# A change to a kernel

A Trainium2 kernel in Tile for eight cores. Each change is traced through the code before it is run; then its result is given, and at the end why.

## The inputs

From the reference program:

~~~python
D_MODEL = 1024
BATCH = 1
SEQ = 1024
DEPTH = 1
DEC_BATCH = 1
DEC_SEQ = 256
PAST_LEN = 128
D_CONV = D_MODEL
CONV_WIDTH = 3
D_MLSTM = D_MODEL
N_MLSTM_HEADS = 4
HEAD_DIM = D_MLSTM // N_MLSTM_HEADS
CHUNK = 128
N_GATE_SLOTS = 4
D_IN = 4 * D_CONV + 5 * D_MLSTM + N_GATE_SLOTS * N_MLSTM_HEADS + 2 * D_MODEL
EPS = 1e-6
NEG_BIG = -1e30
kernel_name = "hybrid_conv_mlstm_bidir_encoder"
_drawn_inputs = setup_float32
def setup_float32(seed: int = 0) -> dict:
    key = jax.random.key(0)
    ks = jax.random.split(key, 20)
    f32 = jnp.float32
    D = D_MODEL
    nrm = lambda k, shape, s: jax.random.normal(k, shape, f32) * s
    forget_base = 3.0 + jnp.linspace(0.0, 3.0, N_MLSTM_HEADS, dtype=f32)
    b_gates = jnp.stack([
        nrm(ks[0], (DEPTH, N_MLSTM_HEADS), 0.1),
        forget_base + nrm(ks[1], (DEPTH, N_MLSTM_HEADS), 0.1),
        nrm(ks[2], (DEPTH, N_MLSTM_HEADS), 0.1),
        forget_base + nrm(ks[3], (DEPTH, N_MLSTM_HEADS), 0.1),
    ], axis=1)
    return {
        "x_prompt": nrm(ks[4], (BATCH, SEQ, D), 1.0),
        "x_sample": nrm(ks[5], (DEC_BATCH, DEC_SEQ, D), 1.0),
        "c_prompt": nrm(ks[6], (BATCH, D), 1.0),
        "c_sample": nrm(ks[7], (DEC_BATCH, D), 1.0),
        "w_ada": nrm(ks[8], (DEPTH, D, 3 * D), 0.1 * D ** -0.5),
        "b_ada": nrm(ks[9], (DEPTH, 3 * D), 0.02),
        "norm_g": 1.0 + nrm(ks[10], (DEPTH, D), 0.02),
        "w_in": nrm(ks[11], (DEPTH, D, D_IN), D ** -0.5),
        "b_gates": b_gates,
        "conv_w": nrm(ks[12], (DEPTH, CONV_WIDTH, D_CONV), CONV_WIDTH ** -0.5),
        "conv_b": nrm(ks[13], (DEPTH, D_CONV), 0.02),
        "mh_norm_g": 1.0 + nrm(ks[14], (DEPTH, D_MLSTM), 0.02),
        "w_proj_conv": nrm(ks[15], (DEPTH, D_CONV, D), D_CONV ** -0.5),
        "w_proj_mlstm": nrm(ks[16], (DEPTH, D_MLSTM, D), D_MLSTM ** -0.5),
        "w_out": nrm(ks[17], (DEPTH, D, D), D ** -0.5),
        "final_norm_g": 1.0 + nrm(ks[18], (D,), 0.02),
    }
def setup_float32(seed=0):
    import zlib
    import numpy as np
    out = dict(_drawn_inputs(seed))
    spreads = {}
    factors = {'b_ada': 6.929,
     'norm_g': 8.0,
     'b_gates': 4.101,
     'conv_b': 172.109,
     'mh_norm_g': 200.0,
     'w_proj_mlstm': 3.117,
     'final_norm_g': 22.149}
    for name, (base, spread) in spreads.items():
        noise = np.random.default_rng([zlib.crc32(name.encode()), seed]).standard_normal(out[name].shape)
        drawn = base * np.exp(spread * noise) if base else spread * noise
        out[name] = jnp.asarray(drawn.astype(out[name].dtype))
    for name, factor in factors.items():
        out[name] = (out[name] * factor).astype(out[name].dtype)
    return out
def setup_inputs():
    return {k: jnp.asarray(v).astype(jnp.bfloat16) for k, v in setup_float32(0).items()}
~~~

## The kernel

This version passes the check below. Parts that the changes do not touch are left out, as marked.

~~~python
import numpy as np
import concourse.bass as bass
import concourse.tile as tile
from concourse import mybir
from concourse.replica_groups import get_cc_xor_peer_info
BF = mybir.dt.bfloat16
F16 = mybir.dt.float16
F32 = mybir.dt.float32
ALU = mybir.AluOpType
ACT = mybir.ActivationFunctionType
AX = mybir.AxisListType
EPS = 1e-6
NEG = -1.0e30
NCH = 14
G8 = [list(range(8))]
ALLAX = ("core_a", "core_b", "hbm")
def input_shard_spec():
    return {
        "w_ada": (None, None, ALLAX),
        "b_ada": (None, ALLAX),
    }
def _tables():
# ... lines 23 to 32 left out
    for p in range(8):
# ... lines 34 to 36 left out
        core[p, :, 3] = 16.0 * (1 - p // 4)
    return const, ident.astype(np.float16), sel, core
def kernel(tc, ins, outs):
    nc = tc.nc
# ... lines 41 to 45 left out
    V, S, PE, GP, SP = nc.vector, nc.scalar, nc.tensor, nc.gpsimd, nc.sync
    x_p, x_s = ins["x_prompt"], ins["x_sample"]
    w_in = ins["w_in"]
    COL = dict(cb=0, cc=1024, cx=2048, cz=3072, q=4096, k=5120, v=6144, o=7168, mz=8192)
    GPRE, GMERGE = 9216, 9232
# ... lines 51 to 54 left out
    ):
        def pmm(shape, dt=F32, name="mm"):
            return ps.tile(shape, dt, tag="mm", bufs=6, name=name)
        def ptr(shape, dt=F32, name="tr"):
            return ps.tile(shape, dt, tag="tr", bufs=2, name=name)
        ET = mybir.EngineType
        order = tc.manual_schedule(engines={ET.PE, ET.DVE, ET.Activation, ET.SP, ET.Pool})
        order.__enter__()
        wada = sb.tile([128, 8, 384], BF, name="wada", tag="wadagm")
        cT = sb.tile([128, 2, 8], BF, name="cT")
        S.dma_start(out=cT[:, 0, :], in_=ins["c_prompt"][0, :].rearrange("(p j) -> p j", j=8))
        S.dma_start(out=cT[:, 1, :], in_=ins["c_sample"][0, :].rearrange("(p j) -> p j", j=8))
        S.preload_act_table_set("natural_log_exp_and_others")
        badar = sb.tile([1, 384], BF, name="badar")
        SP.dma_start(out=badar[:], in_=ins["b_ada"][:, :])
        ng8 = sb.tile([8, 128], BF, name="ng8")
        SP.dma_start(out=ng8[:], in_=ins["norm_g"][0, :].rearrange("(i p) -> i p", p=128))
        SP.dma_start(out=wada[:], in_=ins["w_ada"][0].rearrange("(p j) c -> p j c", j=8))
        identh = sb.tile([128, 128], F16, name="identh")
        SP.dma_start(out=identh[:], in_=identh_d[:, :])
        def pvec(name, src, n, dt=BF):
            t_ = sb.tile([128, n], dt, name=name)
            GP.dma_start(out=t_[:], in_=src)
            return t_
        wg16 = sb.tile([128, 8, 16], BF, name="wg16")
        GP.dma_start(out=wg16[:], in_=w_in[0, :, GPRE:GPRE + 16].rearrange("(k p) c -> p k c", p=128))
        bg = sb.tile([128, 16], BF, name="bg")
        GP.dma_start(out=bg[:], in_=ins["b_gates"].rearrange("o a b -> o (a b)").to_broadcast([128, 16]))
        pid = nc.partition_id()
        hh = pid % 4
        rr = pid // 4
        wvg = sb.tile([128, 8, 260], BF, name="wvg", tag="wch", bufs=NCH)
        xt = []
        for tb in range(5):
            if tb == 4:
                S.dma_start(out=wvg[:, :, 0:256], in_=w_in[0, :, bass.ds(hh * 256 + COL["v"], 256)].rearrange("(k p) c -> p k c", p=128))
            t_ = sb.tile([128, 1024], BF, name=f"x{tb}", tag=f"x{tb}")
            src = x_p[0, bass.ds(rr * 512 + tb * 128, 128), :] if tb < 4 else x_s[0, bass.ds(rr * 128, 128), :]
            S.dma_start(out=t_[:], in_=src)
            xt.append(t_)
        ss = sb.tile([128, 6], F32, name="ss")
        V.memset(ss[:], 1024.0)
        epsc = sb.tile([128, 1], F32, name="epsc")
        V.memset(epsc[:], EPS)
        vt = sb.tile([128, 5, 257], BF, name="vt")
        V.memset(vt[:, :, 256:257], 1.0)
        onesf = sb.tile([128, 128], F32, name="onesf")
        V.memset(onesf[:], 1.0)
        onesr = sb.tile([2, 1], F32, name="onesr")
        V.memset(onesr[:], 1.0)
        onesb = sb.tile([128, 1], BF, name="onesb")
        V.memset(onesb[:], 1.0)
        onesr2 = sb.tile([1, 2], BF, name="onesr2")
        V.memset(onesr2[:], 1.0)
        identb = sb.tile([128, 128], BF, name="identb")
        V.tensor_copy(out=identb[:], in_=identh[:])
        ngb = sb.tile([128, 8], F32, name="ngb")
        hv = V.partition_id() % 4
        pmod = ptr([128, 3, 2], name="pmod")
        png = ptr([128, 8], name="png")
        PE.matmul(png[:], lhsT=ng8[:], rhs=identb[0:8, 0:8], start=True, stop=True)
        V.tensor_copy(out=ngb[:], in_=png[:])
        for i in range(3):
            for j in range(8):
                PE.matmul(pmod[:, i, :], lhsT=wada[:, j, i * 128:(i + 1) * 128], rhs=cT[:, :, j], start=(j == 0), stop=False)
            PE.matmul(pmod[:, i, :], lhsT=badar[:, i * 128:(i + 1) * 128], rhs=onesr2[:], start=False, stop=True)
        mymod = sb.tile([128, 6], F32, name="mymod")
        modi = V.tensor_copy(out=mymod[:].rearrange("p (i c) -> p i c", c=2), in_=pmod[:])
        allmod = sb.tile([128, 8, 6], F32, name="allmod")
# ... lines 124 to 126 left out
        def gated(eng, out, in_):
            i_ = eng.dma_start(out=out, in_=in_)
            tc.add_manual_dep(i_.ins, modi.ins.name, mybir.DependencyInfo(mybir.DependencyClass.Sync, mybir.DependencyReason.DATA), reason="after the modulation send")
            return i_
        def wchunk(name):
            return sb.tile([128, 8, 260], BF, name=name, tag="wch", bufs=NCH)
        def wload(name, src, gate_=False):
            t_ = wchunk(name)
            (gated if gate_ else SP.dma_start)(*((SP,) if gate_ else ()), out=t_[:, :, 0:256], in_=src.rearrange("(k p) c -> p k c", p=128))
            return t_
        def wcols(name, off):
            return wload(name, w_in[0, :, bass.ds(hh * 256 + off, 256)], True)
        wkk = wcols("wk", COL["k"])
        xh = sb.tile([2, 1024], BF, name="xh", tag="xhs")
        gated(SP, xh[0:1, :], x_p[0, bass.ds(512 - rr, 1), :])
        gated(SP, xh[1:2, :], x_s[0, bass.ds(128 - rr, 1), :])
        const = sb.tile([128, 640], F32, name="const")
        gated(SP, const[:], const_d[:, :])
        identf = const[:, 0:128]
        ident2 = identf[0:2, 0:2]
        wq = wcols("wq", COL["q"])
        sel = sb.tile([2, 256], F32, name="sel")
        gated(SP, sel[:], sel_d[:, :])
        u01 = sb.tile([128, 4], F32, name="u01")
        gated(SP, u01[:], core_d[bass.ds(pid, 1), :, :].rearrange("o p c -> (o p) c"))
        wmz = wcols("wmz", COL["mz"])
        wo = wcols("wo", COL["o"])
        wcc = wcols("wcc", COL["cc"])
        wcx = wcols("wcx", COL["cx"])
        wcb = wcols("wcb", COL["cb"])
        wcz = wcols("wcz", COL["cz"])
        cw = sb.tile([128, 2, 3], BF, name="cw")
        for i in range(3):
            gated(GP, cw[:, :, i], ins["conv_w"][0, i, bass.ds(hh * 256, 256)].rearrange("(b p) -> p b", p=128))
        cbias = sb.tile([128, 2], BF, name="cbias")
        gated(GP, cbias[:], ins["conv_b"][0, bass.ds(hh * 256, 256)].rearrange("(b p) -> p b", p=128))
        mhg = sb.tile([128, 2], BF, name="mhg")
        gated(GP, mhg[:], ins["mh_norm_g"][0, bass.ds(hh * 256, 256)].rearrange("(b p) -> p b", p=128))
        fgc = sb.tile([128, 8], BF, name="fgc")
        gated(GP, fgc[:], ins["final_norm_g"].rearrange("(i p) -> p i", p=128))
        wm = [wload(f"wm{i}", w_in[0, :, GMERGE + 256 * i:GMERGE + 256 * (i + 1)]) for i in range(8)]
        wpm = [wload(f"wpm{i}", ins["w_proj_mlstm"][0, :, 256 * i:256 * (i + 1)]) for i in range(4)]
        wpc = [wload(f"wpc{i}", ins["w_proj_conv"][0, :, 256 * i:256 * (i + 1)]) for i in range(4)]
        wou = [wload(f"wou{i}", ins["w_out"][0, :, 256 * i:256 * (i + 1)]) for i in range(4)]
        mhalf = sb.tile([128, 5], F32, name="mhalf")
        GP.memset(mhalf[:], -0.5)
        rstd = sb.tile([128, 6], F32, name="rstd")
        sqj = sb.tile([128, 1024], BF, name="sqj", tag="sqj")
        sqv = sb.tile([128, 1024], BF, name="sqv", tag="u")
        xn = [None] * 6
        hT = sb.tile([128, 8, 642], F16, name="hT")
        warm = pmm([128, 384], name="warm")
        ptp = [pmm([128, 2, 512], F16, name="ptp") for _ in range(4)]
        pts = [ptr([128, 4, 128], F16, name="pts") for _ in range(2)]
        def sumsq(tb, on_v):
            np_ = 128 if tb < 5 else 2
            xx = xt[tb] if tb < 5 else xh
            if on_v:
                return V.scalar_tensor_tensor(out=sqv[0:np_, :], in0=xx[:], scalar=1.0, in1=xx[:], op0=ALU.mult, op1=ALU.mult, accum_out=ss[0:np_, tb:tb + 1])
            return S.activation(out=sqj[0:np_, :], in_=xx[:], func=ACT.Square, accum_out=ss[0:np_, tb:tb + 1])
        def rstds(g0, g1):
            S.activation(out=rstd[:, g0:g1], in_=ss[:, g0:g1], func=ACT.Ln, scale=1.0 / 1024, bias=epsc[:, 0:1])
            S.activation(out=rstd[:, g0:g1], in_=rstd[:, g0:g1], func=ACT.Exp, scale=-0.5)
        def normed(tb, dst, on_v=True):
            np_ = 128 if tb < 5 else 2
            xx = xt[tb] if tb < 5 else xh
            xn[tb] = xx[:].bitcast(F16)
            if on_v:
                V.tensor_scalar(out=xn[tb], in0=xx[:], scalar1=rstd[0:np_, tb:tb + 1], scalar2=None, op0=ALU.mult)
            else:
                S.activation(out=xn[tb], in_=xx[:], func=ACT.Copy, scale=rstd[0:np_, tb:tb + 1])
            if dst is not None:
                turned(tb, dst)
        def turned(tb, dst):
            np_ = 128 if tb < 5 else 2
            for k in range(8):
                PE.transpose(dst(tb, k), xn[tb][:, k * 128:(k + 1) * 128], identh[0:np_, 0:np_])
        def warmup(n):
            for _ in range(n):
                PE.matmul(warm[:], lhsT=identb[:], rhs=wada[:, 0, :], start=True, stop=True)
        dstp = lambda tb_, k: ptp[k // 2][:, k % 2, tb_ * 128:(tb_ + 1) * 128]
        warmup(8)
        sumsq(0, False)
        sumsq(1, False)
        sumsq(2, True)
        rstds(0, 2)
        sumsq(3, False)
        normed(0, dstp)
        normed(1, dstp)
        rstds(2, 4)
        sumsq(4, False)
        rstds(4, 5)
        V.tensor_copy(out=wvg[:, :, 256:260], in_=wg16[:].rearrange("p k (s h) -> p k s h", h=4)[:, :, :, bass.ds(hv, 1)].rearrange("p k s o -> p k (s o)"))
        bg4 = sb.tile([128, 4], F32, name="bg4")
        V.tensor_copy(out=bg4[:], in_=bg[:].rearrange("p (s h) -> p s h", h=4)[:, :, bass.ds(hv, 1)].rearrange("p s o -> p (s o)"))
        modv = allmod[:].rearrange("p r (i c) -> p (r i) c", c=2)
        gs = sb.tile([128, 2, 8], F32, name="gs")
        for c in range(2):
            V.scalar_tensor_tensor(out=gs[:, c, :], in0=modv[:, 8:16, c], scalar=1.0, in1=ngb[:], op0=ALU.add, op1=ALU.mult)
        shp = modv[:, 0:8, :]
        def evict(c, k, a, b, src, on_v):
            if on_v:
                V.tensor_scalar(out=hT[:, k, a:b], in0=src, scalar1=gs[:, c, k:k + 1], scalar2=shp[:, k, c:c + 1], op0=ALU.mult, op1=ALU.add)
            else:
                S.activation(out=hT[:, k, a:b], in_=src, func=ACT.Identity, scale=gs[:, c, k:k + 1], bias=shp[:, k, c:c + 1])
        normed(2, dstp)
        normed(3, dstp)
        KORD = (0, 6, 1, 7, 2, 5, 3, 4)
        for k in KORD:
            evict(0, k, 0, 512, ptp[k // 2][:, k % 2, :], k < 5)
            if k == 1:
                normed(4, None)
        pvs = [pmm([128, 260], name="pv") for _ in range(2)]
        for k in KORD:
            for tb in range(2):
                PE.matmul(pvs[tb][:], lhsT=hT[:, k, tb * 128:(tb + 1) * 128], rhs=wvg[:, k, :], start=(k == KORD[0]), stop=(k == KORD[-1]))
            if k == 7:
                turned(4, lambda tb_, k_: pts[k_ // 4][:, k_ % 4, :])
        xoT = sb.tile([128, 8, 160], F16, name="xoT")
        for k2 in range(4):
            V.tensor_copy(out=xoT[:, 2 * k2:2 * k2 + 2, 0:128], in_=ptp[k2][:, :, bass.ds(hv * 128, 128)])
        for k in range(8):
            evict(1, k, 512, 640, pts[k // 4][:, k % 4, :], k < 4)
        for k4 in range(2):
            V.tensor_copy(out=xoT[:, 4 * k4:4 * k4 + 4, 128:160], in_=pts[k4][:, :, bass.ds(hv * 32, 32)])
        gate = sb.tile([128, 2, 8], F32, name="gate")
        V.tensor_copy(out=gate[:].rearrange("p c k -> p k c"), in_=modv[:, 16:24, :])
        hown = sb.tile([128, 8, 160], F16, name="hown")
        gph = GP.partition_id() % 4
        rown = sb.tile([128, 2], F32, name="rown")
        GP.tensor_copy(out=rown[:, 0:1], in_=rstd[:, bass.ds(gph, 1)])
        GP.tensor_copy(out=rown[:, 1:2], in_=rstd[:, 4:5])
        rhl = sb.tile([128, 2, 2], BF, name="rhl")
        GP.tensor_copy(out=rhl[:, 0, :], in_=rown[:])
        GP.tensor_tensor(out=rhl[:, 1, :], in0=rown[:], in1=rhl[:, 0, :], op=ALU.subtract)
        GP.tensor_copy(out=hown[:, :, 0:128], in_=hT[:, :, bass.ds(gph * 128, 128)])
        GP.tensor_copy(out=hown[:, :, 128:160], in_=hT[:, :, bass.ds(gph * 32 + 512, 32)])
        ghalf = sb.tile([128, 2, 8], F32, name="ghalf")
        V.tensor_scalar(out=ghalf[:], in0=gate[:], scalar1=0.5, scalar2=None, op0=ALU.mult)
        order.__exit__(None, None, None)
        order = tc.manual_schedule(engines={ET.PE})
        order.__enter__()
        cwf = sb.tile([128, 2, 3], F32, name="cwf")
        GP.tensor_scalar(out=cwf[:], in0=cw[:], scalar1=0.5, scalar2=None, op0=ALU.mult)
        cbf = sb.tile([128, 2], F32, name="cbf")
        GP.tensor_scalar(out=cbf[:], in0=cbias[:], scalar1=0.5, scalar2=None, op0=ALU.mult)
        mhf = sb.tile([128, 2], F32, name="mhf")
        GP.tensor_scalar(out=mhf[:], in0=mhg[:], scalar1=0.25, scalar2=None, op0=ALU.mult)
        fgf = sb.tile([128, 8], F32, name="fgf")
        GP.tensor_copy(out=fgf[:], in_=fgc[:])
        gt = sb.tile([128, 5, 4], F32, name="gt")
        for tb in range(5):
            if tb > 1:
                pv = pmm([128, 260], name="pv")
                for k in range(8):
                    PE.matmul(pv[:], lhsT=hT[:, k, tb * 128:(tb + 1) * 128], rhs=wvg[:, k, :], start=(k == 0), stop=(k == 7))
            else:
                pv = pvs[tb]
            S.activation(out=vt[:, tb, 0:256], in_=pv[:, 0:256], func=ACT.Copy)
            V.tensor_tensor(out=gt[:, tb, :], in0=pv[:, 256:260], in1=bg4[:], op=ALU.add)
        lf2 = sb.tile([128, 5, 2], F32, name="lf2")
        i2 = sb.tile([128, 5, 2], F32, name="i2")
        g4 = gt[:].rearrange("p t (d s) -> p t d s", s=2)
        V.tensor_copy(out=i2[:], in_=g4[:, :, :, 0])
        nab = wk.tile([128, 5, 2], F32, name="nab")
        fpre = wk.tile([128, 5, 2], F32, name="fpre")
        V.tensor_copy(out=fpre[:], in_=g4[:, :, :, 1])
        V.scalar_tensor_tensor(out=nab[:], in0=fpre[:], scalar=-1.0, in1=fpre[:], op0=ALU.mult, op1=ALU.min)
        S.activation(out=nab[:], in_=nab[:], func=ACT.Exp)
        S.activation(out=nab[:], in_=nab[:], func=ACT.Ln, bias=1.0)
        V.scalar_tensor_tensor(out=lf2[:], in0=fpre[:], scalar=0.0, in1=nab[:], op0=ALU.min, op1=ALU.subtract)
        def proj_T(w_, blk, a, b, p_):
            for k in range(8):
                PE.matmul(p_[:, 0:b - a], lhsT=w_[:, k, blk * 128:(blk + 1) * 128], rhs=hT[:, k, a:b], start=(k == 0), stop=(k == 7))
        CH = ((0, 320), (320, 640))
        zm = sb.tile([128, 2, 640], BF, name="zm", tag="x4")
        NST = 2 * 2 * 257 + 2
        NTS, T0S = (48, 64, 48), (0, 48, 112)
        mystate = sb.tile([128, NST], F16, name="mystate")
        pst_t = sb.tile([128, NST], F16, name="pst_t")
        yc = sb.tile([128, 4, 2, 160], BF, name="yc")
        ym = sb.tile([128, 4, 2, 160], BF, name="ym")
        yck = sb.tile([128, 4, 2, 160], BF, name="yck")
        ymk = sb.tile([128, 4, 2, 160], BF, name="ymk")
        oalls = [[sb.tile([n_, 4, 1024], BF, name=f"oall{i}_{q}") for q in range(2)] for i, n_ in enumerate((128, 64))]
        ccm = tc.collective(replica_groups=G8, shared_outs=[t_[:] for t_ in (pst_t, yck, ymk, *oalls[0], *oalls[1])], sems=9)
        cc = ccm.__enter__()
        def peer_of(core, x, node):
            return get_cc_xor_peer_info(core, x, node_id_4=node)
        def exchange(sem, sends, dst):
            for arm in tc.SwitchCoreId(engines=[ET.Pool], n=128):
                rank = arm.logical % 8
                total = 0
                for x, o_, i_ in sends:
                    peer = peer_of(arm.logical, x, arm.node_id_4)
                    o_ = o_(rank) if callable(o_) else o_
                    i_ = i_(rank ^ x) if callable(i_) else i_
                    cc.remote_dma(o_, i_, remote_sem=cc.sems[sem], pid=peer.peer_pid, routing_id=peer.peer_routing_id, dma_engine_mask=peer.peer_dma_mask)
                    total += peer_of(arm.logical ^ x, x, arm.node_id_4).peer_dma_mask.bit_count()
                cc.wait_inc(cc.sems[sem], total, acquire=[dst[:]])
        def gates_block(blk, mid=None):
            for a, b in CH:
                pz = pmm([128, 320], name="pz")
                proj_T(wmz, blk, a, b, pz)
                if mid is not None and a == 0:
                    mid()
                tz = wk.tile([128, 320], F32, name="tz", tag="tz")
                S.activation(out=tz[:], in_=pz[:], func=ACT.Tanh, scale=0.5)
                V.scalar_tensor_tensor(out=tz[:], in0=tz[:], scalar=1.0, in1=pz[:], op0=ALU.add, op1=ALU.mult)
                po = pmm([128, 320], name="po")
                proj_T(wo, blk, a, b, po)
                to = wk.tile([128, 320], F32, name="to", tag="yb")
                S.activation(out=to[:], in_=po[:], func=ACT.Tanh, scale=0.5)
                V.scalar_tensor_tensor(out=zm[:, blk, a:b], in0=to[:], scalar=1.0, in1=tz[:], op0=ALU.add, op1=ALU.mult)
        def conv_u(blk, mid=None):
            u = sb.tile([128, 644], BF, name=f"u{blk}", tag="u")
            for a, b in ((0, 321), (321, 642)):
                pc = pmm([128, 321], name="pc")
                proj_T(wcc, blk, a, b, pc)
                ccs = wk.tile([128, 321], F32, name="ccs")
                S.activation(out=ccs[:], in_=pc[:], func=ACT.Copy)
                if mid is not None:
                    mid(0 if a == 0 else 2)
                px = pmm([128, 321], name="px")
                proj_T(wcx, blk, a, b, px)
                if mid is not None:
# ... lines 353 to 355 left out
                else:
                    V.tensor_tensor(out=u[:, 322:513], in0=ccs[:, 0:191], in1=px[:, 0:191], op=ALU.mult)
                    V.tensor_tensor(out=u[:, 515:643], in0=ccs[:, 191:319], in1=px[:, 191:319], op=ALU.mult)
                    hv2 = wk.tile([128, 2], F32, name="hv2")
                    V.tensor_tensor(out=hv2[:], in0=ccs[:, 319:321], in1=px[:, 319:321], op=ALU.mult)
                    GP.tensor_scalar(out=u[:, 0:514:513], in0=u01[:, 0:2], scalar1=hv2[:, 0:1], scalar2=None, op0=ALU.mult)
                    GP.tensor_scalar(out=u[:, 514:644:129], in0=u01[:, 0:2], scalar1=hv2[:, 1:2], scalar2=None, op0=ALU.mult)
            y = sb.tile([128, 642], BF, name=f"yconv{blk}")
            V.tensor_scalar(out=y[:], in0=u[:, 0:642], scalar1=cwf[:, blk, 0:1], scalar2=cbf[:, blk:blk + 1], op0=ALU.mult, op1=ALU.add)
            for i in (1, 2):
                t_ = wk.tile([128, 642], BF, name="yt")
                V.tensor_scalar(out=t_[:], in0=u[:, i:i + 642], scalar1=cwf[:, blk, i:i + 1], scalar2=None, op0=ALU.mult)
                V.tensor_tensor(out=y[:], in0=y[:], in1=t_[:], op=ALU.add)
            return y
        def conv_y(blk, y, mid=None):
            for n_, (a, b, ya) in enumerate(((0, 512, 0), (512, 640, 514))):
                if mid is not None and n_:
                    mid(0)
                n = b - a
                pb = pmm([128, 512], name="pb")
                proj_T(wcb, blk, a, b, pb)
                yb = wk.tile([128, 512], F32, name="yb", tag="yb")
                V.tensor_tensor(out=yb[:, 0:n], in0=y[:, ya:ya + n], in1=pb[:, 0:n], op=ALU.mult)
                pz = pmm([128, 512], name="pcz")
                proj_T(wcz, blk, a, b, pz)
                tz = wk.tile([128, 512], F32, name="tcz", tag="tz")
                S.activation(out=tz[:, 0:n], in_=pz[:, 0:n], func=ACT.Tanh, scale=0.5)
                V.scalar_tensor_tensor(out=tz[:, 0:n], in0=tz[:, 0:n], scalar=1.0, in1=pz[:, 0:n], op0=ALU.add, op1=ALU.mult)
                dst = yc[:, :, blk, 0:128] if a == 0 else yc[:, :, blk, 128:160]
                V.tensor_tensor(out=dst, in0=yb[:, 0:n].rearrange("p (h t) -> p h t", h=4), in1=tz[:, 0:n].rearrange("p (h t) -> p h t", h=4), op=ALU.mult)
        kT = sb.tile([128, 2, 640], F16, name="kT")
        qT = sb.tile([128, 2, 640], F16, name="qT")
        ib = sb.tile([128, 5, 2], F32, name="ib")
        bcol = sb.tile([128, 5, 2], F32, name="bcol")
        mcol = sb.tile([128, 5, 2], F32, name="mcol")
        bL = sb.tile([128, 2, 2], F32, name="bL")
        Gd = [sb.tile([2, 640], F32, name=f"Gd{d}") for d in range(2)]
        Gbc = [sb.tile([128, 640], F32, name=f"Gbc{d}", tag=f"x{2+d}") for d in range(2)]
        g_d = nc.dram_tensor("g_rows", [2, 640], F32, kind="Internal")
        E_ = sb.tile([2, 2, 2], F32, name="E_")
        SEQ = ((0, 512), (512, 640))
        def halo():
            pth = ptr([128, 8, 2], F16, name="pth")
            i_ = sumsq(5, False)
            tc.add_manual_dep(i_.ins, lastq.ins.name, mybir.DependencyInfo(mybir.DependencyClass.Sync, mybir.DependencyReason.DATA), reason="behind the q projection")
            rstds(5, 6)
            normed(5, lambda tb_, k: pth[:, k, :])
            for c in range(2):
                hal = wk.tile([128, 8], F32, name="hal")
                V.tensor_tensor(out=hal[:], in0=pth[:, :, c], in1=gs[:, c, :], op=ALU.mult)
                V.tensor_tensor(out=hT[:, :, 640 + c], in0=hal[:], in1=shp[:, :, c], op=ALU.add)
        def cums():
            lfd = lf2[:].rearrange("p t d -> p d t")
            pb = ptr([128, 2, 5], name="pb")
            for d in range(2):
                PE.matmul(pb[:, d, :], lhsT=const[:, 384 + 128 * d:512 + 128 * d], rhs=lfd[:, d, :], start=True, stop=True)
            pT = ptr([128, 2, 5], name="pT")
            PE.matmul(pT[:], lhsT=onesf[:], rhs=lfd, start=True, stop=True)
            cum = sb.tile([128, 2, 5], F32, name="cum")
            for d in range(2):
                o_, r_ = cum[:, d, 0:4], pT[:, d, 0:4]
                if d:
                    o_, r_ = o_[:, ::-1], r_[:, ::-1]
                V.tensor_tensor_scan(out=o_, data0=onesf[:, 0:4], data1=r_, initial=0.0, op0=ALU.mult, op1=ALU.add)
            V.tensor_copy(out=cum[:, :, 4], in_=pT[:, :, 4])
            exc = sb.tile([128, 2, 5], F32, name="exc")
            V.tensor_tensor(out=exc[:], in0=cum[:], in1=pT[:], op=ALU.subtract)
            bv = bcol[:].rearrange("p t d -> p d t")
            V.tensor_tensor(out=bv, in0=exc[:], in1=pb[:], op=ALU.add)
            V.tensor_tensor(out=ib[:], in0=i2[:], in1=bcol[:], op=ALU.subtract)
            for d in range(2):
                V.tensor_copy(out=bL[:, 0, d:d + 1], in_=cum[:, d, 3 * (1 - d):3 * (1 - d) + 1])
            V.tensor_copy(out=bL[:, 1, :], in_=cum[:, :, 4])
        def rows():
            for si, (a, b) in enumerate(SEQ):
                pr = ptr([2, b - a], name=f"prow{si}")
                for tb in ((0, 1, 2, 3), (4,))[si]:
                    PE.transpose(pr[:, tb % 4 * 128:tb % 4 * 128 + 128], ib[:, tb, :], identf)
                for d in range(2):
                    o_, r_ = Gd[d][:, a:b], pr[:]
                    if d:
                        o_, r_ = o_[:, ::-1], r_[:, ::-1]
                    V.tensor_tensor_scan(out=o_, data0=onesr[:].to_broadcast([2, b - a]), data1=r_, initial=NEG, op0=ALU.mult, op1=ALU.max)
            for d in range(2):
                e_ = Gd[0][:, 511:640:128] if d == 0 else Gd[1][:, 0:513:512]
                V.tensor_scalar(out=E_[:, :, d], in0=e_, scalar1=sel[:, 128 * d:128 * d + 1], scalar2=None, op0=ALU.mult)
            for d in range(2):
                GP.dma_start(out=g_d[d:d + 1, :], in_=Gd[d][d:d + 1, :])
            for d in range(2):
                GP.dma_start(out=Gbc[d][:], in_=g_d[d:d + 1, :].to_broadcast([128, 640]))
        mEb = sb.tile([128, 2], BF, name="mEb")
        wst = sb.tile([128, 5], F32, name="wst")
        def endm():
            pE = ptr([128, 2, 2], name="pE")
            PE.matmul(pE[:], lhsT=onesf[0:2, :], rhs=E_[:].rearrange("p s d -> p (s d)"), start=True, stop=True)
            mE = sb.tile([128, 2, 2], F32, name="mE")
            V.tensor_tensor(out=mE[:], in0=pE[:], in1=bL[:], op=ALU.add)
            V.tensor_tensor(out=mE[:], in0=mE[:], in1=bL[:], op=ALU.max)
            mEs = sb.tile([128, 2], F32, name="mEs")
            V.tensor_scalar(out=mEs[:], in0=mE[:, :, 0], scalar1=u01[:, 1:2], scalar2=None, op0=ALU.mult)
            V.scalar_tensor_tensor(out=mEs[:], in0=mE[:, :, 1], scalar=u01[:, 0:1], in1=mEs[:], op0=ALU.mult, op1=ALU.add)
            V.tensor_copy(out=mEb[:], in_=mEs[:])
            bLs = sb.tile([128, 2], F32, name="bLs")
            V.tensor_scalar(out=bLs[:], in0=bL[:, :, 0], scalar1=u01[:, 1:2], scalar2=None, op0=ALU.mult)
            V.scalar_tensor_tensor(out=bLs[:], in0=bL[:, :, 1], scalar=u01[:, 0:1], in1=bLs[:], op0=ALU.mult, op1=ALU.add)
            V.tensor_tensor(out=bLs[:], in0=bLs[:], in1=mEb[:], op=ALU.subtract)
            ibs = sb.tile([128, 5], F32, name="ibs")
            V.tensor_scalar(out=ibs[:], in0=ib[:, :, 0], scalar1=u01[:, 1:2], scalar2=None, op0=ALU.mult)
            V.scalar_tensor_tensor(out=ibs[:], in0=ib[:, :, 1], scalar=u01[:, 0:1], in1=ibs[:], op0=ALU.mult, op1=ALU.add)
            S.activation(out=wst[:, 0:4], in_=ibs[:, 0:4], func=ACT.Exp, bias=bLs[:, 0:1])
            S.activation(out=wst[:, 4:5], in_=ibs[:, 4:5], func=ACT.Exp, bias=bLs[:, 1:2])
        def gcols():
            pgc = ptr([128, 5, 2, 2], name="pgc")
            for tb in range(5):
                for d in range(2):
                    PE.transpose(pgc[:, tb, d, :], Gd[d][:, tb * 128:(tb + 1) * 128], ident2)
            for d in range(2):
                V.tensor_tensor(out=mcol[:, :, d], in0=pgc[:, :, d, d], in1=bcol[:, :, d], op=ALU.add)
        def proj_k(blk, n_):
            a, b = CH[n_]
            p_ = pmm([128, 320], name="pk")
            proj_T(wkk, blk, a, b, p_)
            S.activation(out=kT[:, blk, a:b], in_=p_[:], func=ACT.Copy, scale=1.0 / 16)
        def proj_q(blk, n_):
            a, b = CH[n_]
            p_ = pmm([128, 320], name="pq")
            proj_T(wq, blk, a, b, p_)
            return S.activation(out=qT[:, blk, a:b], in_=p_[:], func=ACT.Copy)
        rB = sb.tile([128, 160], F32, name="rB")
        rsq = sb.tile([128, 160], BF, name="rsq")
        def rown_rows():
            prB = ptr([128, 2, 128], name="prB")
            for c in range(2):
                for q in range(2):
                    PE.matmul(prB[:, c, :], lhsT=rhl[:, q, c:c + 1].to_broadcast([128, 128]), rhs=identb[:], start=(q == 0), stop=(q == 1))
            V.tensor_copy(out=rB[:, 0:128], in_=prB[:, 0, :])
            V.tensor_copy(out=rB[:, 128:160], in_=prB[:, 1, bass.ds(hv * 32, 32)])
            S.activation(out=rsq[:], in_=rB[:], func=ACT.Square, scale=float(np.sqrt(8 * EPS)))
        proj_k(0, 0)
        proj_k(0, 1)
# ... lines 496 to 504 left out
        kt = sb.tile([128, 5, 256], F16, name="kt", tag="x0")
        vw = sb.tile([128, 5, 257], F16, name="vw", tag="x1")
        for tbs in ((0, 1, 2, 3), (4,)):
            pk_ = pmm([128, len(tbs), 2, 128], F16, name="pkt")
            for tb in tbs:
                for blk in range(2):
                    PE.transpose(pk_[:, tb % 4, blk, :], kT[:, blk, tb * 128:(tb + 1) * 128], identh[:])
            for t0_ in tbs[::2]:
                t1_ = min(t0_ + 2, tbs[-1] + 1)
                V.tensor_copy(out=kt[:, t0_:t1_, :], in_=pk_[:, t0_ - tbs[0]:t1_ - tbs[0]].rearrange("p t b c -> p t (b c)"))
        gates_block(0, endm)
        for tb in range(5):
            V.tensor_scalar(out=vw[:, tb, :], in0=vt[:, tb, :], scalar1=wst[:, tb:tb + 1], scalar2=None, op0=ALU.mult)
        for si, tbs in enumerate(((0, 1, 2, 3), (4,))):
            for blk in range(2):
                pst = pmm([128, 257], name="pst")
                for n_, tb in enumerate(tbs):
                    PE.matmul(pst[:], lhsT=kt[:, tb, blk * 128:(blk + 1) * 128], rhs=vw[:, tb, :], start=(n_ == 0), stop=(n_ == len(tbs) - 1))
                o_ = (si * 2 + blk) * 257
                lastst = S.activation(out=mystate[:, o_:o_ + 257], in_=pst[:], func=ACT.Copy, scale=1.0 / 16)
        V.tensor_copy(out=mystate[:, NST - 2:NST].bitcast(BF), in_=mEb[:])
        exchange(0, [(4, pst_t[:], mystate[:])], pst_t)
        gcols()
        halo()
        def after_state(i_):
            tc.add_manual_dep(i_.ins, lastst.ins.name, mybir.DependencyInfo(mybir.DependencyClass.Sync, mybir.DependencyReason.DATA), reason="behind the state exchange")
        Wd = {}
        for sj in range(5):
            pS = pmm([128, 512], name="pS")
            a, b = (0, 512) if sj < 4 else (512, 640)
            for blk in range(2):
                PE.matmul(pS[:, 0:b - a], lhsT=kT[:, blk, sj * 128:(sj + 1) * 128], rhs=qT[:, blk, a:b], start=(blk == 0), stop=(blk == 1))
            for d in range(2):
                if sj == 4:
# ... lines 539 to 543 left out
                D = sb.tile([128, hi - lo], BF, name=f"D{sj}_{d}")
                dg = wk.tile([128, 128], F32, name="dg", bufs=3)
                dlo = sj * 128
                after_state(V.tensor_tensor(out=dg[:], in0=Gbc[d][:, dlo:dlo + 128], in1=const[:, 128 * (1 + d):128 * (2 + d)], op=ALU.add))
                S.activation(out=D[:, dlo - lo:dlo - lo + 128], in_=dg[:], func=ACT.Exp, scale=-1.0, bias=ib[:, sj, d:d + 1])
                if d == 0 and hi > dlo + 128:
                    after_state(S.activation(out=D[:, 128:hi - lo], in_=Gbc[d][:, dlo + 128:hi], func=ACT.Exp, scale=-1.0, bias=ib[:, sj, d:d + 1]))
                if d == 1 and dlo > lo:
                    after_state(S.activation(out=D[:, 0:dlo - lo], in_=Gbc[d][:, lo:dlo], func=ACT.Exp, scale=-1.0, bias=ib[:, sj, d:d + 1]))
                W_ = D
                lastw = V.tensor_tensor(out=W_[:], in0=pS[:, lo - a:hi - a], in1=D[:], op=ALU.mult)
                Wd[sj, d] = (W_, lo)
        gates_block(1)
        mrec = sb.tile([128, 2], F32, name="mrec")
        i_ = V.tensor_copy(out=mrec[:], in_=pst_t[:, NST - 2:NST].bitcast(BF))
        tc.add_manual_dep(i_.ins, lastw.ins.name, mybir.DependencyInfo(mybir.DependencyClass.Sync, mybir.DependencyReason.DATA), reason="behind the scores")
        mt = sb.tile([128, 2, 5], F32, name="mt")
        fac = sb.tile([128, 2, 5], F32, name="fac")
        pfac = sb.tile([128, 2, 5], F32, name="pfac")
        emm = sb.tile([128, 2, 5], F32, name="emm")
        for d in range(2):
            mp = sb.tile([128, 2], F32, name=f"mp{d}")
            V.tensor_scalar(out=mp[:], in0=mrec[:], scalar1=u01[:, d:d + 1], scalar2=None, op0=ALU.mult)
            bp = sb.tile([128, 5], F32, name=f"bp{d}")
            V.tensor_scalar(out=bp[:, 0:4], in0=bcol[:, 0:4, d], scalar1=mp[:, 0:1], scalar2=None, op0=ALU.add)
            V.tensor_scalar(out=bp[:, 4:5], in0=bcol[:, 4:5, d], scalar1=mp[:, 1:2], scalar2=None, op0=ALU.add)
            V.tensor_tensor(out=mt[:, d, :], in0=mcol[:, :, d], in1=bp[:], op=ALU.max)
            V.tensor_tensor(out=fac[:, d, :], in0=mcol[:, :, d], in1=mt[:, d, :], op=ALU.subtract)
            V.tensor_tensor(out=pfac[:, d, :], in0=bp[:], in1=mt[:, d, :], op=ALU.subtract)
        S.activation(out=fac[:], in_=fac[:], func=ACT.Exp)
        S.activation(out=pfac[:], in_=pfac[:], func=ACT.Exp)
        S.activation(out=emm[:], in_=mt[:], func=ACT.Exp, scale=-1.0)
# ... lines 576 to 578 left out
        def fbp(tb, c0, c1, oF, oB, oP):
            for d, o_ in ((0, oF), (1, oB)):
                js = [4] if tb == 4 else [j for j in range(4) if (j <= tb if d == 0 else j >= tb)]
                for n_, j in enumerate(js):
                    W_, lo = Wd[j, d]
                    PE.matmul(o_, lhsT=W_[:, tb * 128 - lo:(tb + 1) * 128 - lo], rhs=vt[:, j, c0:c1], start=(n_ == 0), stop=(n_ == len(js) - 1))
            for blk in range(2):
                b_ = ((0 if tb < 4 else 1) * 2 + blk) * 257
                PE.matmul(oP, lhsT=qT[:, blk, tb * 128:(tb + 1) * 128], rhs=pst_t[:, b_ + c0:b_ + c1], start=(blk == 0), stop=(blk == 1))
        dsb = sb.tile([128, 3, 5], F32, name="dsb")
        dn = sb.tile([128, 2, 5], F32, name="dn")
        rd = sb.tile([128, 2, 5], F32, name="rd")
        cf = sb.tile([128, 3, 5], F32, name="cf")
# ... lines 592 to 607 left out
        hss = sb.tile([128, 5], F32, name="hss")
        hms = []
        for tb in range(5):
# ... lines 611 to 613 left out
            hm = sb.tile([128, 256], F32, name=f"hm{tb}")
# ... lines 615 to 617 left out
            hj = wk.tile([128, 256], F32, name="hj")
            S.activation(out=hj[:], in_=hm[:], func=ACT.Square, accum_out=hss[:, tb:tb + 1])
            hms.append(hm)
        hrs = sb.tile([128, 5], F32, name="hrs")
        GP.tensor_scalar(out=hss[:], in0=hss[:], scalar1=1.0 / 256, scalar2=EPS, op0=ALU.mult, op1=ALU.add)
        GP.tensor_tensor(out=hrs[:], in0=hss[:], in1=mhalf[:], op=ALU.pow)
        hbs = []
        for tb in range(5):
            hb = sb.tile([128, 256], BF, name=f"hb{tb}")
            S.activation(out=hb[:], in_=hms[tb][:], func=ACT.Copy, scale=hrs[:, tb:tb + 1])
            hbs.append(hb)
        def ym_part(tb):
            pt = ptr([128, 2, 128], BF, name="pht")
            for blk in range(2):
                PE.transpose(pt[:, blk, :], hbs[tb][:, blk * 128:(blk + 1) * 128], identb[:])
            for blk in range(2):
                if tb < 4:
                    V.scalar_tensor_tensor(out=ym[:, tb, blk, 0:128], in0=pt[:, blk, :], scalar=mhf[:, blk:blk + 1], in1=zm[:, blk, tb * 128:(tb + 1) * 128], op0=ALU.mult, op1=ALU.mult)
                else:
                    V.scalar_tensor_tensor(out=ym[:, :, blk, 128:160], in0=pt[:, blk, :].rearrange("p (h t) -> p h t", h=4), scalar=mhf[:, blk:blk + 1], in1=zm[:, blk, 512:640].rearrange("p (h t) -> p h t", h=4), op0=ALU.mult, op1=ALU.mult)
        def a2a(sem, y_, yk):
            exchange(sem, [(d_, (lambda k: yk[:, k % 4]), (lambda k: y_[:, k % 4])) for d_ in (1, 2, 3, 0)], yk)
# ... lines 640 to 647 left out
        gm = sb.tile([128, 16, 160], BF, name="gm", tag="wadagm")
# ... lines 649 to 658 left out
        mgs = [sb.tile([128, 8, NTS[pc]], BF, name=f"mg{pc}") for pc in range(3)]
        def merge(pc, m0):
            n = NTS[pc]
            ts = slice(T0S[pc], T0S[pc] + n)
            acc = wk.tile([128, 4, n], F32, name="acc", tag="tz")
            acc2 = wk.tile([128, 4, n], F32, name="acc2", tag="yb")
            for y_, w_, g0, dst in ((ymk, wpm, 8, acc), (yck, wpc, 0, acc2)):
                pp = pmm([128, 4, n], name="pp")
                for m in range(4):
                    for k in range(8):
                        PE.matmul(pp[:, m, :], lhsT=w_[(m0 + m) // 2][:, k, (m0 + m) % 2 * 128:(m0 + m) % 2 * 128 + 128], rhs=y_[:, k // 2, k % 2, ts], start=(k == 0), stop=(k == 7))
                V.scalar_tensor_tensor(out=dst[:], in0=gm[:, g0 + m0:g0 + m0 + 4, ts], scalar=1.0, in1=pp[:], op0=ALU.add, op1=ALU.mult)
            V.tensor_tensor(out=mgs[pc][:, m0:m0 + 4, :], in0=acc[:], in1=acc2[:], op=ALU.add)
        stats = {}
        ptO, pss = {}, {}
        gB = sb.tile([128, 8, 48], F32, name="gB")
        fgB = sb.tile([128, 8, 48], BF, name="fgB")
        ex = lambda t_, n: t_.rearrange("p (k o) -> p k o", o=1).to_broadcast([128, 8, n])
        GP.tensor_copy(out=gB[:, :, 0:16], in_=ex(ghalf[:, 0, :], 16))
        GP.tensor_copy(out=gB[:, :, 16:48], in_=ex(ghalf[:, 1, :], 32))
        GP.tensor_copy(out=fgB[:], in_=ex(fgc[:], 48))
        def wproj(po, pc, m):
            for k in range(8):
                PE.matmul(po, lhsT=wou[m // 2][:, k, (m % 2) * 128:(m % 2) * 128 + 128], rhs=mgs[pc][:, k, :], start=(k == 0), stop=(k == 7))
        def project(pc, m0, nm):
# ... lines 684 to 690 left out
            res = wk.tile([128, nm, n], F32, name="res", tag="tz")
            V.tensor_tensor(out=res[:], in0=po[:], in1=g_, op=ALU.mult)
            V.tensor_tensor(out=res[:], in0=res[:], in1=xoT[:, ms, t0:t0 + n], op=ALU.add)
            sq = wk.tile([128, nm, n], BF, name="sq", bufs=3)
            S.activation(out=sq[:], in_=res[:], func=ACT.Square)
            rfg = wk.tile([128, nm, n], BF, name="rfg", bufs=3)
# ... lines 697 to 699 left out
        def project_t(pc, ms):
            n = NTS[pc]
            if ms[0] == 0:
                ptO[pc] = [pmm([n, 1024 >> pc // 2], BF, name="ptO") for _ in range(1 + pc // 2)]
                pss[pc] = ptr([n, 1], name="pss")
            for m in ms:
                if m == 0:
                    PE.matmul(pss[pc][:], lhsT=rsq[:, T0S[pc]:T0S[pc] + n], rhs=onesb[:], start=True, stop=False)
                PE.matmul(pss[pc][:], lhsT=stats[pc, m][0], rhs=onesb[:], start=False, stop=(m == 7))
            for m in ms:
                o_ = m * 128 if pc < 2 else m % 4 * 128
                PE.transpose(ptO[pc][m // 4 if pc == 2 else 0][:, o_:o_ + 128], stats[pc, m][1], identb[:])
        def place(pc):
            p0 = 64 * (pc // 2)
            return oalls[pc % 2], p0, slice(p0, p0 + NTS[pc])
        def finish(pc):
            n = NTS[pc]
            frr = sb.tile([n, 1], F32, name=f"frr{pc}")
# ... lines 718 to 768 left out
~~~

## The check

Each version is built for the chip and then run in the instruction-level simulator with its race detector on. The run must end, and the outputs must be finite and agree with the reference within bounds. A version can fail by a data race, a semaphore race, a deadlock, NaN or inf, wrong values, a read of memory that it has not written, or a refusal by the build. The simulator fills memory that was never written with NaN and refuses most reads of bytes that still belong to an earlier tile. Tile gives a tile its slot at its first write; tiles of one tag take their slots in the order in which the code first writes them, while other ready work may be reordered; a deadlock over slots is found when the kernel is built. The race detector takes semaphore waits and drains, with what follows from them, as order. Queue order serves between TensorE's matmuls and transposes, except in the row-tile case below; on another engine it does not order a compute instruction's write after an earlier compute instruction's read, whatever the distance. It also counts as data races, when nothing orders them, two engines on one PSUM bank and 32-partition quadrant, reads included; two matmuls from different row tiles of one tiling mode into one bank and quadrant; and two Pool instructions in which different Q7 cores both read or both write the same 16 partitions, the cores being counted from each operand's start partition. A wait on an engine's compute instruction covers its earlier compute instructions. Most reads of SBUF or PSUM bytes last written under another tensor's name are refused, padding included.

## Change 1, to the kernel above

~~~diff
--- before.py
+++ after.py
@@ -65,21 +65,15 @@
         S.dma_start(out=cT[:, 0, :], in_=ins["c_prompt"][0, :].rearrange("(p j) -> p j", j=8))
         S.dma_start(out=cT[:, 1, :], in_=ins["c_sample"][0, :].rearrange("(p j) -> p j", j=8))
         S.preload_act_table_set("natural_log_exp_and_others")
+        SP.dma_start(out=wada[:], in_=ins["w_ada"][0].rearrange("(p j) c -> p j c", j=8))
+        ng8 = sb.tile([8, 128], BF, name="ng8")
+        SP.dma_start(out=ng8[:], in_=ins["norm_g"][0, :].rearrange("(i p) -> i p", p=128))
         badar = sb.tile([1, 384], BF, name="badar")
         SP.dma_start(out=badar[:], in_=ins["b_ada"][:, :])
-        ng8 = sb.tile([8, 128], BF, name="ng8")
-        SP.dma_start(out=ng8[:], in_=ins["norm_g"][0, :].rearrange("(i p) -> i p", p=128))
-        SP.dma_start(out=wada[:], in_=ins["w_ada"][0].rearrange("(p j) c -> p j c", j=8))
         identh = sb.tile([128, 128], F16, name="identh")
         SP.dma_start(out=identh[:], in_=identh_d[:, :])
-        def pvec(name, src, n, dt=BF):
-            t_ = sb.tile([128, n], dt, name=name)
-            GP.dma_start(out=t_[:], in_=src)
-            return t_
         wg16 = sb.tile([128, 8, 16], BF, name="wg16")
-        GP.dma_start(out=wg16[:], in_=w_in[0, :, GPRE:GPRE + 16].rearrange("(k p) c -> p k c", p=128))
         bg = sb.tile([128, 16], BF, name="bg")
-        GP.dma_start(out=bg[:], in_=ins["b_gates"].rearrange("o a b -> o (a b)").to_broadcast([128, 16]))
         pid = nc.partition_id()
         hh = pid % 4
         rr = pid // 4
@@ -87,13 +81,16 @@
         xt = []
         for tb in range(5):
             if tb == 4:
-                S.dma_start(out=wvg[:, :, 0:256], in_=w_in[0, :, bass.ds(hh * 256 + COL["v"], 256)].rearrange("(k p) c -> p k c", p=128))
+                SP.dma_start(out=wg16[:], in_=w_in[0, :, GPRE:GPRE + 16].rearrange("(k p) c -> p k c", p=128))
+                for k0 in (0, 4):
+                    S.dma_start(out=wvg[:, k0:k0 + 4, 0:256], in_=w_in[0, k0 * 128:k0 * 128 + 512, bass.ds(hh * 256 + COL["v"], 256)].rearrange("(k p) c -> p k c", p=128))
+                SP.dma_start(out=bg[:], in_=ins["b_gates"].rearrange("o a b -> o (a b)").to_broadcast([128, 16]))
             t_ = sb.tile([128, 1024], BF, name=f"x{tb}", tag=f"x{tb}")
             src = x_p[0, bass.ds(rr * 512 + tb * 128, 128), :] if tb < 4 else x_s[0, bass.ds(rr * 128, 128), :]
             S.dma_start(out=t_[:], in_=src)
             xt.append(t_)
         ss = sb.tile([128, 6], F32, name="ss")
-        V.memset(ss[:], 1024.0)
+        V.memset(ss[:], 1.0)
         epsc = sb.tile([128, 1], F32, name="epsc")
         V.memset(epsc[:], EPS)
         vt = sb.tile([128, 5, 257], BF, name="vt")
@@ -182,11 +179,10 @@
             np_ = 128 if tb < 5 else 2
             xx = xt[tb] if tb < 5 else xh
             if on_v:
-                return V.scalar_tensor_tensor(out=sqv[0:np_, :], in0=xx[:], scalar=1.0, in1=xx[:], op0=ALU.mult, op1=ALU.mult, accum_out=ss[0:np_, tb:tb + 1])
-            return S.activation(out=sqj[0:np_, :], in_=xx[:], func=ACT.Square, accum_out=ss[0:np_, tb:tb + 1])
+                return V.scalar_tensor_tensor(out=sqv[0:np_, :], in0=xx[:], scalar=1.0 / 1024, in1=xx[:], op0=ALU.mult, op1=ALU.mult, accum_out=ss[0:np_, tb:tb + 1])
+            return S.activation(out=sqj[0:np_, :], in_=xx[:], func=ACT.Square, scale=1.0 / 32, accum_out=ss[0:np_, tb:tb + 1])
         def rstds(g0, g1):
-            S.activation(out=rstd[:, g0:g1], in_=ss[:, g0:g1], func=ACT.Ln, scale=1.0 / 1024, bias=epsc[:, 0:1])
-            S.activation(out=rstd[:, g0:g1], in_=rstd[:, g0:g1], func=ACT.Exp, scale=-0.5)
+            V.tensor_scalar(out=rstd[:, g0:g1], in0=ss[:, g0:g1], scalar1=EPS, scalar2=-0.5, op0=ALU.add, op1=ALU.pow)
         def normed(tb, dst, on_v=True):
             np_ = 128 if tb < 5 else 2
             xx = xt[tb] if tb < 5 else xh
@@ -204,21 +200,18 @@
         def warmup(n):
             for _ in range(n):
                 PE.matmul(warm[:], lhsT=identb[:], rhs=wada[:, 0, :], start=True, stop=True)
-        dstp = lambda tb_, k: ptp[k // 2][:, k % 2, tb_ * 128:(tb_ + 1) * 128]
+        tcol = lambda k: ptp[k % 2 * 2 + k // 4][:, k // 2 % 2]
+        dstp = lambda tb_, k: tcol(k)[:, tb_ * 128:(tb_ + 1) * 128]
         warmup(8)
         sumsq(0, False)
-        sumsq(1, False)
-        sumsq(2, True)
-        rstds(0, 2)
-        sumsq(3, False)
-        normed(0, dstp)
-        normed(1, dstp)
-        rstds(2, 4)
-        sumsq(4, False)
-        rstds(4, 5)
+        sumsq(1, True)
+        sumsq(2, False)
+        for tb in range(4):
+            rstds(tb, tb + 1)
+            normed(tb, dstp)
+            if tb == 1:
+                sumsq(3, False)
         V.tensor_copy(out=wvg[:, :, 256:260], in_=wg16[:].rearrange("p k (s h) -> p k s h", h=4)[:, :, :, bass.ds(hv, 1)].rearrange("p k s o -> p k (s o)"))
-        bg4 = sb.tile([128, 4], F32, name="bg4")
-        V.tensor_copy(out=bg4[:], in_=bg[:].rearrange("p (s h) -> p s h", h=4)[:, :, bass.ds(hv, 1)].rearrange("p s o -> p (s o)"))
         modv = allmod[:].rearrange("p r (i c) -> p (r i) c", c=2)
         gs = sb.tile([128, 2, 8], F32, name="gs")
         for c in range(2):
@@ -229,24 +222,29 @@
                 V.tensor_scalar(out=hT[:, k, a:b], in0=src, scalar1=gs[:, c, k:k + 1], scalar2=shp[:, k, c:c + 1], op0=ALU.mult, op1=ALU.add)
             else:
                 S.activation(out=hT[:, k, a:b], in_=src, func=ACT.Identity, scale=gs[:, c, k:k + 1], bias=shp[:, k, c:c + 1])
-        normed(2, dstp)
-        normed(3, dstp)
-        KORD = (0, 6, 1, 7, 2, 5, 3, 4)
-        for k in KORD:
-            evict(0, k, 0, 512, ptp[k // 2][:, k % 2, :], k < 5)
-            if k == 1:
-                normed(4, None)
         pvs = [pmm([128, 260], name="pv") for _ in range(2)]
-        for k in KORD:
+        for k in range(8):
+            evict(0, k, 0, 256, tcol(k)[:, 0:256], k % 2 == 0)
             for tb in range(2):
-                PE.matmul(pvs[tb][:], lhsT=hT[:, k, tb * 128:(tb + 1) * 128], rhs=wvg[:, k, :], start=(k == KORD[0]), stop=(k == KORD[-1]))
-            if k == 7:
-                turned(4, lambda tb_, k_: pts[k_ // 4][:, k_ % 4, :])
-        xoT = sb.tile([128, 8, 160], F16, name="xoT")
-        for k2 in range(4):
-            V.tensor_copy(out=xoT[:, 2 * k2:2 * k2 + 2, 0:128], in_=ptp[k2][:, :, bass.ds(hv * 128, 128)])
+                PE.matmul(pvs[tb][:], lhsT=hT[:, k, tb * 128:(tb + 1) * 128], rhs=wvg[:, k, :], start=(k == 0), stop=(k == 7))
+        for k in range(8):
+            evict(0, k, 256, 512, tcol(k)[:, 256:512], k % 2 == 0)
+        sumsq(4, True)
+        rstds(4, 5)
+        normed(4, None)
+        pv2 = pmm([128, 260], name="pv")
+        for k in range(8):
+            PE.matmul(pv2[:], lhsT=hT[:, k, 256:384], rhs=wvg[:, k, :], start=(k == 0), stop=(k == 7))
+        pvs.append(pv2)
+        turned(4, lambda tb_, k_: pts[k_ // 4][:, k_ % 4, :])
         for k in range(8):
             evict(1, k, 512, 640, pts[k // 4][:, k % 4, :], k < 4)
+        bg4 = sb.tile([128, 4], F32, name="bg4")
+        V.tensor_copy(out=bg4[:], in_=bg[:].rearrange("p (s h) -> p s h", h=4)[:, :, bass.ds(hv, 1)].rearrange("p s o -> p (s o)"))
+        xoT = sb.tile([128, 8, 160], F16, name="xoT")
+        for b_ in range(4):
+            k0 = b_ // 2 + 4 * (b_ % 2)
+            V.tensor_copy(out=xoT[:, k0:k0 + 3:2, 0:128], in_=ptp[b_][:, :, bass.ds(hv * 128, 128)])
         for k4 in range(2):
             V.tensor_copy(out=xoT[:, 4 * k4:4 * k4 + 4, 128:160], in_=pts[k4][:, :, bass.ds(hv * 32, 32)])
         gate = sb.tile([128, 2, 8], F32, name="gate")
@@ -276,7 +274,7 @@
         GP.tensor_copy(out=fgf[:], in_=fgc[:])
         gt = sb.tile([128, 5, 4], F32, name="gt")
         for tb in range(5):
-            if tb > 1:
+            if tb > 2:
                 pv = pmm([128, 260], name="pv")
                 for k in range(8):
                     PE.matmul(pv[:], lhsT=hT[:, k, tb * 128:(tb + 1) * 128], rhs=wvg[:, k, :], start=(k == 0), stop=(k == 7))
~~~

### Trace

1. Hunks, in order.
 - Loads: `wada` moves ahead of `ng8` and `badar` on SP; the `wg16` and `bg` loads move from Pool to SP at `tb == 4`; the `wvg` load is split into two halves of four k; `pvec` is removed.
 - Statistics: the `ss` fill becomes 1.0; the 1/1024 moves into `sumsq`; `rstds` becomes one DVE add/pow.
 - Start order: `tcol` remaps k to the `ptp` banks; sumsq/rstds/normed are interleaved; the `bg4` copy moves later.
 - Middle: eviction runs in two 256-column halves; `pv2`, a third `pv` tile of tag "mm", is added before `turned(4)`; the `xoT` copies follow the sample evictions with a new k stride.
 - Gate loop: the test becomes `tb > 2`.

2. Loads. Do the halves cover `wvg`? k0 = 0 takes rows 0..511 into k 0..3, and k0 = 4 takes rows 512..1023 into k 4..7. Columns 256:260 come from the DVE copy of `wg16`, issued before any eviction, so the whole [128,8,260] tile is written before the matmuls. `wg16` and `bg` still have one writer each under the same names, and `pvec` has no caller in the printed lines.

3. Statistics. Square with scale 1/32 sums x²/1024, and the DVE form multiplies by 1/1024, so `ss` holds the mean either way. `scalar1=EPS, scalar2=-0.5` with add and pow gives (mean + EPS)^-0.5, as the removed Ln/Exp pair did. Column 5 has only two written rows; the other rows hold the fill of 1.0, giving a finite rstd near 1 in place of the former 1024/1024. The values agree.

4. `normed` overwrites `xt[tb]` in place as F16. Trip tb=0: sumsq(0) on ACT, rstds(0,1), normed(0). tb=1: sumsq(1) ran on DVE earlier, then normed(1), then sumsq(3) on ACT. tb=2 uses sumsq(2) on ACT. tb=3 follows sumsq(3). Each statistic is traced before its own overwrite, and Tile places the waits between ACT reads and DVE writes. No read sees scaled data.

5. Bank map. tcol(0) = ptp[0] half 0; tcol(2) = ptp[0] half 1; tcol(4), tcol(6) = ptp[1]; tcol(1), tcol(3) = ptp[2]; tcol(5), tcol(7) = ptp[3]. For `xoT`, `k0 = b_ // 2 + 4 * (b_ % 2)` gives 0, 4, 1, 5, and `k0:k0+3:2` selects (0,2), (4,6), (1,3), (5,7). For b_=3 the slice is 5:8:2, inside 8. The map is consistent.

6. Slots of tag "mm", `bufs=6`. The first writes in code order: `warm` by `warmup(8)` (slot 1), the four `ptp` through `normed(0, dstp)`. Transposes for k=0 write ptp[0], k=1 ptp[2], k=4 ptp[1], k=5 ptp[3] (slots 2 to 5). Then `pvs[0]` takes slot 6 and `pvs[1]` takes slot 1, since `warm` has its last printed use at the warmup. All six slots are now occupied. Each `ptp` is [128,2,512] F16, 2 KiB, one full bank; with the two "tr" banks all eight banks are spoken for.

7. `pv2 = pmm([128, 260], name="pv")` is the next first write: `PE.matmul(pv2[:], lhsT=hT[:, k, 256:384], ...)` at k=0. Which tile can give it a slot? A tile is released only after all its accessors.
 - `ptp[0..3]`: the eviction of columns 256:512 is traced earlier, but the last accessor of each is `V.tensor_copy(out=xoT[:, k0:k0 + 3:2, 0:128], in_=ptp[b_]...)`, traced after `pv2`.
 - `pvs[0]` and `pvs[1]`: accessors are `S.activation(out=vt[...], in_=pv...)` and `V.tensor_tensor(out=gt[:, tb, :], in0=pv[:, 256:260], in1=bg4[:])`, in the later gate loop.

8. Can the `xoT` copies run before `pv2`? `order = tc.manual_schedule(engines={ET.PE, ET.DVE, ET.Activation, ET.SP, ET.Pool})` covers this stretch until `order.__exit__`, so DVE keeps written order. On DVE that order is: second-half evictions at even k, sumsq(4), rstds(4,5), normed(4), `evict(1, k, ...)` for k = 0..3, `bg4`, then `xoT`. The eviction at k=0 reads `pts[0]`, which is written by `turned(4, ...)` on PE. PE's order is: pv0/pv1 matmuls, the eight `pv2` matmuls, then `turned(4)`. So `xoT` waits for evict(1,0), which waits for turned(4), which stands behind `pv2` on PE, which waits for a slot that `xoT` would free. That is a cycle.

9. Can a `pvs` tile break it instead? The gate loop lies outside the first manual region, so its DVE read could perhaps be pulled forward if the scheduler allows it. It reads `bg4`, though, and the `bg4` copy now stands on DVE after evict(1, 0..3). That again needs `turned(4)`, behind `pv2`. In the version before, the copy of `bg4` came ahead of the evictions; the move closes this exit too. The cycle therefore holds even with free reordering of the gate loop.

10. Was the count tight before as well? There, only two `pv` tiles were written before the `xoT` copies, `turned(4)` came on PE inside the pv loop, and the third `pv` came in the gate loop, where it could wait for `xoT` without holding up anything that `xoT` needs. The old order resolved; the new one needs seven live banks from six.

11. Could `pts` take a different route? It is of tag "tr", `bufs=2`, and its predecessors `png` and `pmod` have been read by the `ngb` and `mymod` copies, so `pts` finds slots. That does not help, because its write is held only by PE order behind `pv2`.

12. Remaining places. `pvs.append(pv2)` with `tb > 2` gives tb=2 its own tile; accumulation groups lie in separate banks with start at k=0 and stop at k=7. `hT` columns 256:384 are evicted before `pv2` reads them. Nothing else stands out.

13. Ranking. The slot cycle follows from written order on PE and DVE alone and is certain on every schedule; nothing in the other hunks is found to fail. The forecast is a deadlock over the "mm" slots at `pv2`, found when the kernel is built.

Verdict before the run: it deadlocks (chance of passing: 4 in 100).

### Result

The version deadlocked.

~~~text
concourse.bass_interp.DeadlockException: Deadlock detected!
Tile pv_380 (needed by I-381, InstMatmult from kernel.py::237) is waiting for a slot of tag 'mm' of pool 'ps' (bufs=6); all of that tag's slots are held by ptp_281, ptp_282, ptp_283, ptp_284, pv_343, pv_344.
Tile wm5_244 (needed by I-245, InstDMACopy from kernel.py::132) is waiting for a slot of tag 'wch' of pool 'sb' (bufs=14); all of that tag's slots are held by wcb_220, wcc_216, wcx_218, wcz_222, wk_199, wm0_234, wm1_236, wm2_238, wm3_240, wm4_242, wmz_212, wo_214, wq_206, wvg_126.
If the tiles on a line above must be live at the same time, raise bufs= for their tag or give some of them another tag.
Core 0, ins I-247, InstDMACopy from kernel.py::132 deadlocked waiting for instruction I-245, InstDMACopy from kernel.py::132 to start in instruction I-247
Core 0, ins I-249, InstDMACopy from kernel.py::132 deadlocked waiting for instruction I-247, InstDMACopy from kernel.py::132 to start in instruction I-249
Core 0, ins I-265, InstDMACopy from kernel.py::132 deadlocked waiting for instruction I-263, InstDMACopy from kernels/tile_own_c
~~~

## Trying a fix

Steps 7 to 9 found it: `pv_380` is `pv2`, the holders `ptp_281` to `ptp_284` await the `xoT` copies, and `pv_343`, `pv_344` await the gate loop. Copying `xoT` straight after the second-half evictions frees the `ptp` slots; `wm5_244` merely waits for a weight slot behind this.

~~~diff
--- before.py
+++ after.py
@@ -230,4 +230,8 @@
         for k in range(8):
             evict(0, k, 256, 512, tcol(k)[:, 256:512], k % 2 == 0)
+        xoT = sb.tile([128, 8, 160], F16, name="xoT")
+        for b_ in range(4):
+            k0 = b_ // 2 + 4 * (b_ % 2)
+            V.tensor_copy(out=xoT[:, k0:k0 + 3:2, 0:128], in_=ptp[b_][:, :, bass.ds(hv * 128, 128)])
         sumsq(4, True)
         rstds(4, 5)
@@ -242,8 +246,4 @@
         bg4 = sb.tile([128, 4], F32, name="bg4")
         V.tensor_copy(out=bg4[:], in_=bg[:].rearrange("p (s h) -> p s h", h=4)[:, :, bass.ds(hv, 1)].rearrange("p s o -> p (s o)"))
-        xoT = sb.tile([128, 8, 160], F16, name="xoT")
-        for b_ in range(4):
-            k0 = b_ // 2 + 4 * (b_ % 2)
-            V.tensor_copy(out=xoT[:, k0:k0 + 3:2, 0:128], in_=ptp[b_][:, :, bass.ds(hv * 128, 128)])
         for k4 in range(2):
             V.tensor_copy(out=xoT[:, 4 * k4:4 * k4 + 4, 128:160], in_=pts[k4][:, :, bass.ds(hv * 32, 32)])
~~~

The moved copies need only the finished `ptp` transposes and evictions, so DVE reaches them without `turned(4)`, and each `ptp` then has no accessor left. `pv2` gets a slot, and tb=3 and tb=4 can take others. No tile or byte is added. The remaining risk is a fault that the build-time deadlock hid, in the new statistics, the split loads or the left-out lines; the printed parts show none. Chance of passing: 88 in 100.

The patched version stopped with an error in the simulator.

~~~text
concourse.bass_interp.WorkerFailure: Worker process crashed during simulation: 1 (exit code 1), 2 (exit code 1), 3 (exit code 1), 4 (exit code 1), 5 (exit code 1), 6 (exit code 1), 7 (exit code 1), 8 (exit code 1)
Worker 1 raised NotImplementedError: DVE TensorScalarPtr wait:S[Activation_88]>=1 out=[dt.float32@rstd_276_set:[[6, 128], [1, 1]]] in=[dt.float32@ss_141_set:[[6, 128], [1, 1]], 0.000001, -0.5] op0=AluOpType.add reverse0=False op1=AluOpType.pow reverse1=False apply_transpose=False is_tensor_scalar_addr=False is_scalar_tensor_tensor=False is_tensor_tensor_scan=False negate_second_output=False  update:S[DVE_88]++1 layer=timed_kernel: pow has no VectorE implementation on trn2 (neuron-cc rejects it); use GpSimd
(The other workers' errors are in this exception's `raised`, and on stderr.)
~~~

### A second try, on top of the first

The first fault is gone: no slot message remains, and another one that the deadlock hid now shows. The message names a `TensorScalarPtr` on DVE, from `ss_141` column 0 to `rstd_276` column 0, with 0.000001, -0.5 and op1 `pow`. That is `rstds(0, 1)`, the line that change 1 put in place of the `Ln`/`Exp` pair; VectorE has no `pow` on trn2. Step 3 checked only its arithmetic. Every call of `rstds` shares the line, `halo` included; the other printed `pow`, for `hrs`, already runs on GpSimd. A repair must form (mean + EPS)^-0.5 on an engine that can. GpSimd would do, but puts each `normed` behind Pool's gated loads and a library form not printed for immediates. The ScalarE pair fits: `epsc` is still filled, the table set is preloaded, and only `scale=1.0 / 1024` must stay away, since `ss` already holds the mean.

~~~diff
--- before.py
+++ after.py
@@ -183,5 +183,6 @@
             return S.activation(out=sqj[0:np_, :], in_=xx[:], func=ACT.Square, scale=1.0 / 32, accum_out=ss[0:np_, tb:tb + 1])
         def rstds(g0, g1):
-            V.tensor_scalar(out=rstd[:, g0:g1], in0=ss[:, g0:g1], scalar1=EPS, scalar2=-0.5, op0=ALU.add, op1=ALU.pow)
+            S.activation(out=rstd[:, g0:g1], in_=ss[:, g0:g1], func=ACT.Ln, bias=epsc[:, 0:1])
+            S.activation(out=rstd[:, g0:g1], in_=rstd[:, g0:g1], func=ACT.Exp, scale=-0.5)
         def normed(tb, dst, on_v=True):
             np_ = 128 if tb < 5 else 2
~~~

`Ln` of mean plus EPS, then `Exp` of -0.5 times it, gives the same value as the original pair, and unwritten rows of column 5 hold Ln(1 + EPS), finite. On ACT each pair waits only for its own `sumsq`, on DVE each `normed` waits for its pair, and no earlier ACT work waits for a later one, so no cycle arises. What remains is risk from a third fault in unprinted lines or the new load order. Chance of passing: 88 in 100.

The patched version passed the check.

The patched version passes: the copies freed a slot for `pv2`, and the `Ln`/`Exp` pair replaced the refused `pow`. The patch cures both faults; it was not run on a chip. It gives up the single DVE `rstds` instruction and places four `xoT` copies before `sumsq(4, True)`. The first try's "the printed parts show none" was false, since the `pow` on VectorE stands in the printed diff of change 1. "On ACT each pair waits only for its own `sumsq`" is too narrow: a pair also stands behind the ACT work written before it, as `rstds(0, 1)` behind `sumsq(2, False)`, and no cycle comes of that. No run tested each other hunk alone.

## Why change 1 failed

The deciding rule is Tile's: a tile needs a free slot at its first write, and under `tc.manual_schedule` PE and DVE keep the written order, so the reader that frees the slot may not stand behind that write. Before the change, the third `pv` was written in the gate loop, with nothing that `xoT` needs behind it.

The second rule comes from the simulator's message: on trn2 `pow` has no VectorE implementation. Before the change `rstds` used ScalarE, and `hrs` used GpSimd.

On a chip. The build stops while the instructions are being ordered, so no program exists and nothing reaches a chip.

The trace in hindsight. The forecast was right for the first fault. Steps 6 to 8 decided it, and step 9 rightly shut the other exit through `bg4`.

Step 10 holds: the old order put the `xoT` copies ahead of the sample evictions on DVE, and its third `pv` came after `turned(4)` on PE.

Step 3 compared the values of the new `rstds` and did not ask whether VectorE can run `pow`. Step 12's "Nothing else stands out" therefore missed a second fault, which the deadlock hid until the first try removed the deadlock. Step 13's "nothing in the other hunks is found to fail" repeats that miss. The patched version keeps the new scaling of `ss`, and its pass agrees with step 3 on the values.

To carry over. When a tile is added to a full tag inside a manually ordered stretch, find what still uses each slot holder and check that at least one holder can be released without any of its uses standing behind the new tile's first write, directly or through the written order of the engines. When an operation moves to another engine, check that the engine has it as well as that the arithmetic agrees.
